# A change to a kernel

A Trainium2 kernel in raw Bass. Each change is traced through the code before it is run; then its result is given, and at the end why.

## The inputs

From the reference program:

~~~python
D_MODEL = 1024
BATCH = 1
SEQ = 512
DEPTH = 2
DEC_BATCH = 8
DEC_SEQ = 16
PAST_LEN = 128
CHUNK = 64
Q_BLOCK = 128
N_EVEN = (DEPTH + 1) // 2
N_ODD = DEPTH // 2
D_FF = ((8 * D_MODEL // 3 + 127) // 128) * 128
EPS = 1e-6
NEG_INF = -1e30
LRU_W = D_MODEL // 2
LRU_BLOCKS = 8
LRU_BLOCK = LRU_W // LRU_BLOCKS
LRU_C = 8.0
CONV_W = 4
FOX_HEADS = 8
FOX_DH = (D_MODEL // 2) // FOX_HEADS
FOX_W = FOX_HEADS * FOX_DH
EVEN_MIX_W = LRU_W + FOX_W
EVEN_PROJ = 2 * LRU_W + 3 * FOX_W + FOX_HEADS
DIFF_HEADS = 8
DIFF_DH = D_MODEL // (2 * DIFF_HEADS)
DIFF_W = DIFF_HEADS * 2 * DIFF_DH
ROT_DIM = DIFF_DH // 4
ROPE_THETA = 500000.0
kernel_name = 'streaming_hybrid_rglru_fox_diffattn_step'
_drawn_inputs = setup_inputs
def setup_inputs(seed: int = 0) -> dict:
    key = jax.random.key(seed)
    ks = jax.random.split(key, 24)
    nrm = jax.random.normal
    f32 = jnp.float32
    u = jax.random.uniform(ks[18], (N_EVEN, LRU_W), f32, 0.9, 0.999)
    s = u ** (1.0 / LRU_C)
    return {
        'x_prompt': nrm(ks[0], (BATCH, SEQ, D_MODEL), f32),
        'x_sample': nrm(ks[1], (DEC_BATCH, DEC_SEQ, D_MODEL), f32),
        'cache_fox_k': nrm(ks[2], (N_EVEN, DEC_BATCH, PAST_LEN, FOX_HEADS, FOX_DH), f32),
        'cache_fox_v': nrm(ks[3], (N_EVEN, DEC_BATCH, PAST_LEN, FOX_HEADS, FOX_DH), f32),
        'cache_fox_logf': jax.nn.log_sigmoid(2.0 + 0.5 * nrm(ks[4], (N_EVEN, DEC_BATCH, PAST_LEN, FOX_HEADS), f32)),
        'state_lru_h': 0.5 * nrm(ks[5], (N_EVEN, DEC_BATCH, LRU_W), f32),
        'state_lru_conv': nrm(ks[6], (N_EVEN, DEC_BATCH, CONV_W - 1, LRU_W), f32),
        'cache_diff_k': nrm(ks[7], (N_ODD, DEC_BATCH, PAST_LEN, DIFF_HEADS, 2 * DIFF_DH), f32),
        'cache_diff_v': nrm(ks[8], (N_ODD, DEC_BATCH, PAST_LEN, DIFF_HEADS, 2 * DIFF_DH), f32),
        'norm_g': 1.0 + 0.05 * nrm(ks[9], (DEPTH, 6, D_MODEL), f32),
        'w_ffn_in': nrm(ks[10], (DEPTH, 2, D_MODEL, 2 * D_FF), f32) * D_MODEL ** -0.5,
        'w_ffn_out': nrm(ks[11], (DEPTH, 2, D_FF, D_MODEL), f32) * D_FF ** -0.5,
        'w_in_even': nrm(ks[12], (N_EVEN, D_MODEL, EVEN_PROJ), f32) * D_MODEL ** -0.5,
        'b_fox_f': 2.0 + 0.5 * nrm(ks[13], (N_EVEN, FOX_HEADS), f32),
        'lru_conv_w': nrm(ks[14], (N_EVEN, CONV_W, LRU_W), f32) * CONV_W ** -0.5,
        'lru_conv_b': 0.01 * nrm(ks[15], (N_EVEN, LRU_W), f32),
        'lru_w_gates': nrm(ks[16], (N_EVEN, LRU_BLOCKS, LRU_BLOCK, 2 * LRU_BLOCK), f32) * LRU_BLOCK ** -0.5,
        'lru_b_gates': 0.01 * nrm(ks[17], (N_EVEN, LRU_BLOCKS, 2 * LRU_BLOCK), f32),
        'lru_lambda': jnp.log(s) - jnp.log1p(-s),
        'w_out_even': nrm(ks[19], (N_EVEN, EVEN_MIX_W, D_MODEL), f32) * EVEN_MIX_W ** -0.5,
        'w_in_odd': nrm(ks[20], (N_ODD, D_MODEL, 3 * DIFF_W), f32) * D_MODEL ** -0.5,
        'diff_lambda': 0.1 * nrm(ks[21], (N_ODD, 4, DIFF_DH), f32),
        'diff_subln_g': 1.0 + 0.05 * nrm(ks[22], (N_ODD, 2 * DIFF_DH), f32),
        'w_out_odd': nrm(ks[23], (N_ODD, DIFF_W, D_MODEL), f32) * DIFF_W ** -0.5,
    }
def setup_inputs(seed=0):
    import zlib
    import numpy as np
    out = dict(_drawn_inputs(seed))
    spreads = {}
    factors = {'lru_b_gates': 8.0}
    for name, (base, spread) in spreads.items():
        noise = np.random.default_rng([zlib.crc32(name.encode()), seed]).standard_normal(out[name].shape)
        drawn = base * np.exp(spread * noise) if base else spread * noise
        out[name] = jnp.asarray(drawn.astype(out[name].dtype))
    for name, factor in factors.items():
        out[name] = (out[name] * factor).astype(out[name].dtype)
    return out
~~~

## The kernel

This version passes the check below. Parts that the changes do not touch are left out, as marked.

~~~python
from contextlib import ExitStack
import concourse.bass as bass
from concourse import mybir
F32 = mybir.dt.float32
F32R = mybir.dt.float32r
ACT = mybir.ActivationFunctionType
ALU = mybir.AluOpType
AX = mybir.AxisListType
P = 128
EPS = 1e-6
D = 1024
KD = D // P
SEQ = 512
NS, TS = 8, 16
PAST = 128
TOK = SEQ + NS * TS
NT = TOK // P
# ... lines 18 to 24 stand in the diff
DH = 64
CW = 4
UP = CW - 1 + SEQ
US = CW - 1 + TS
# ... lines 29 to 32 left out
BW = 512
SLOT = BW + TOK
C_ID, C_UT, C_ONE, C_SL, C_NT, C_NC, C_UB = (i * P for i in (0, 1, 2, 5, 6, 7, 8))
# ... lines 36 to 38 left out
C_ALL = C_NS + TS
R_BUF, R_H0, R_CW, R_CB, R_LAM, R_BR, R_BI = 0, 24, 32, 36, 37, 38, 39
R_ALL = 40
UNITS = {}
# ... lines 43 to 46 left out
    UNITS[_name] = _at
    _at += _n
RESULT = [(UNITS[_n], KD if _n[1] == "O" else KF) for _n in ("B0", "EO", "B1", "B2", "OO", "B3")]
CHUNKS = {"A0": 0, "EG": KF, "A1": KF + CL, "A2": 2 * KF + CL, "A3": 3 * KF + CL}
XT = {"pre0": 0, "pre1": 5, "yE": 10, "pre2": 15, "pre3": 20, "pre4": 25, "yO": 30, "pre5": 35}
# ... lines 52 to 55 left out
def build_trunk(nc, a, o):
    ctx = ExitStack()
    with ctx:
        def sb(name, shape, dt=F32):
            return ctx.enter_context(nc.sbuf_tensor(name, shape, dt))
        def sem(name):
            return ctx.enter_context(nc.semaphore(name))
        x = sb("x", [P, NT, D])
        tok = sb("tok", [P, NT, D])
        xT_hi = sb("xT_hi", [P, KD, TOK], F32R)
        xT_lo = sb("xT_lo", [P, KD, TOK], F32R)
        raw = sb("raw", [P, 4, D])
        w_hi = sb("w_hi", [P, 2, SLOT], F32R)
        w_lo = sb("w_lo", [P, 2, SLOT], F32R)
        gain = sb("gain", [P, 2, D])
        arena = sb("arena", [P, 3 * NT * D])
        att = sb("att", [P, 3456])
        scratch = sb("scratch", [P, D])
        con = sb("con", [P, C_ALL])
        par = sb("par", [P, CL, R_ALL])
        small = sb("small", [P, 512])
        ps = ctx.enter_context(nc.psum_tensor("ps", [P, 8, 512], F32))
        psf = ps[:, :, :].rearrange("p b n -> p (b n)")
# ... lines 79 to 97 left out
        bfb = small[:, 136:144]
        lsz, lst1, lst2, lst3 = (small[:, 144 + 44 * i:188 + 44 * i] for i in range(4))
# ... lines 100 to 107 left out
        lo_done = sem("lo_done")
        used = sem("used")
        a_mm = sem("a_mm")
        silu_done = sem("silu_done")
        h_done = sem("h_done")
        m_mm = sem("m_mm")
        m_out = sem("m_out")
# ... lines 115 to 120 left out
        xt_ps = sem("xt_ps")
        xt_hi, xt_lo = sem("xt_hi"), sem("xt_lo")
        vs, ss_, gs = sem("vector_step"), sem("scalar_step"), sem("pool_step")
        t_mm, t_out = sem("t_mm"), sem("t_out")
# ... lines 125 to 131 stand in the diff
        e_abs, e_exp = sem("e_abs"), sem("e_exp")
        cq_mm, cq_done = sem("cq_mm"), sem("cq_done")
        conv_done, gate_mm = sem("conv_done"), sem("gate_mm")
        r_done, i_done, a_done, t_done = sem("r_done"), sem("i_done"), sem("a_done"), sem("t_done")
# ... lines 136 to 152 left out
        pt_mm, pt_done, pv_mm, o_done = sem("pt_mm"), sem("pt_done"), sem("pv_mm"), sem("o_done")
# ... lines 154 to 156 left out
        gate = view(arena, CL * UW, CL, TOK)
        at = CL * UW + CL * TOK
        vE = view(arena, at, NT, LW)
        qTE = view(arena, at + NT * LW, CL, TOK)
        kTE = view(arena, at + 2 * NT * LW, CL, TOK)
        at += 3 * NT * LW
        w_gate = view(arena, at, CL, 2, P)
# ... lines 164 to 171 stand in the diff
        hl_rows = view(arena, at + 488, LW)
        prow = view(att, 0, LW)
        wf_raw = view(att, LW, KD, NH)
        lam_in = view(att, 576, 4, DH)
# ... lines 176 to 181 stand in the diff
        kTO = view(arena, 2 * NT * D, KD, TOK)
        rot = [view(att, 640 * i, NT, 2 * NH, 8) for i in range(4)]
        sub_g = gain[:, 0, 0:P]
        negc = view(scratch, 0, 2, 512)
        stE = view(att, 0, 3, 512)
        ptE = view(att, 2048, 2, 4, P)
        pO = view(att, 0, 3, 2, 512)
        ptO = gain[:, 1, :].rearrange("p (a b c) -> p a b c", a=2, b=4)
        kts = [view(att, 1152 * i, KD, PAST + TS) for i in range(2)]
# ... lines 191 to 196 left out
        def bank(b, n=512, at=0):
            return ps[:, b, at:at + n]
        def out_bank(n, t):
            return (5 * n + t) % 8
        def sp_unit(sp, u, it, src):
            if it is not None or u >= 4:
                sp.wait_ge(lo_done, (u - 3) + 4 * it if it is not None else u - 3)
            dst = raw[:, u % 4, 0:src.shape[-1]] if len(src.shape) == 2 else \
                raw[:, u % 4, :].rearrange("p (k n) -> p k n", n=P)
            sp.dma_start(dst, src).then_inc(raw_in[u % 4], 16)
        def sp_pairs(sp, name, w, stride, pairs):
            u0 = UNITS[name]
# ... lines 209 to 236 left out
        def sp_caches(sp, odd):
            w = (1 + odd) * 512
            kc, vc = (a["cache_diff_k"], a["cache_diff_v"]) if odd else (a["cache_fox_k"], a["cache_fox_v"])
            for s in range(NS):
                if s == 0:
                    sp.wait_ge(lo_done, UNITS["OO"] if odd else UNITS["EO"])
# ... lines 243 to 250 left out
        def _(sp):
# ... lines 252 to 266 left out
            for t in range(NT):
                sp.wait_ge(x_done, 5 * 5 + t + 1)
                dst = o["y_prompt"][0, t * P:(t + 1) * P, :] if t < NP else \
                    o["y_sample"].rearrange("s t d -> (s t) d")
                sp.dma_start(dst, x[:, t, :]).then_inc(out_sem, 16)
            sp.wait_ge(out_sem, 16 * NT)
        def act_hi(act, u, it, n):
            act.wait_ge(raw_in[u % 4], 16 * (u // 4 + 1) + (0 if it is None else 16 * it))
            if it is not None or u >= 2:
                act.wait_ge(used, u - 1 if it is None else (u - 1) + 4 * it)
            return nc.scalar.activation(w_hi[:, u % 2, 0:n], raw[:, u % 4, 0:n], ACT.Copy)
        def dve_lo(dve, u, it, n):
            dve.wait_ge(hi_done, u + 1 if it is None else (u + 1) + 4 * it)
# ... lines 280 to 284 left out
        def act_hi_b(act, u, it, k):
            act_hi(act, u, it, BW)
            nc.scalar.activation(w_hi[:, u % 2, BW:SLOT], at_chunk(k, it), ACT.Copy).then_inc(hi_done, 1)
        def dve_lo_b(dve, u, it, k):
            dve_lo(dve, u, it, BW)
            nc.vector.tensor_tensor(w_lo[:, u % 2, BW:SLOT], at_chunk(k, it),
                                    w_hi[:, u % 2, BW:SLOT].bitcast(F32), ALU.subtract).then_inc(lo_done, 1)
        def reg(base, it, per):
            return base if it is None else base + it * per
        def half_ready(eng, u0, c0, c, it, which, half):
            if half == 0:
                eng.wait_ge(a_mm, reg(2 * (c0 + c) + which + 1, it, 4))
            else:
                eng.wait_ge(used, reg(u0 + 2 * c + which + 1, it, 4))
        FFN_A = ["A0", "A1", "A2", "A3"]
        def act_ffn(act, f, tail):
            u0, c0, b0 = UNITS["A%d" % f], CHUNKS["A%d" % f], UNITS["B%d" % f]
            def gate_half(c, it, half):
                w = HALVES[half][1]
                half_ready(act, u0, c0, c, it, 0, half)
                if it is not None or c0 + c > 0:
                    act.wait_ge(h_done, reg(2 * (c0 + c - 1) + half + 1, it, 4))
                nc.scalar.activation(silu[:, half, 0:w], bank(4 * (c % 2) + half, w), ACT.Silu).then_inc(silu_done, 1)
            def chunk(c, it):
                act_hi(act, u0 + 2 * c + 2, it, D).then_inc(hi_done, 1)
                gate_half(c, it, 0)
                gate_half(c, it, 1)
                act_hi(act, u0 + 2 * c + 3, it, D).then_inc(hi_done, 1)
# ... lines 313 to 322 left out
            act.wait_ge(h_done, 2 * (c0 + KF))
# ... lines 324 to 337 left out
        def dve_ffn(dve, f):
            u0, c0, b0 = UNITS["A%d" % f], CHUNKS["A%d" % f], UNITS["B%d" % f]
            def hidden_half(c, it, half):
                at0, w = HALVES[half]
                half_ready(dve, u0, c0, c, it, 1, half)
                dve.wait_ge(silu_done, reg(2 * (f * KF + c) + half + 1, it, 4))
                dst = hid[:, c, at0:at0 + w] if it is None else \
                    hid[:, bass.ds(it * 2 + c, 1), at0:at0 + w].rearrange("p a n -> p (a n)")
                nc.vector.tensor_tensor(dst, silu[:, half, 0:w], bank(4 * (c % 2) + 2 + half, w),
                                        ALU.mult).then_inc(h_done, 1)
            def chunk(c, it):
                dve_lo(dve, u0 + 2 * c + 2, it, D).then_inc(lo_done, 1)
                hidden_half(c, it, 0)
                hidden_half(c, it, 1)
                dve_lo(dve, u0 + 2 * c + 3, it, D).then_inc(lo_done, 1)
# ... lines 353 to 362 left out
            dve.wait_ge(h_done, 2 * (c0 + KF))
            for k in range(1, 4):
                dve_lo_b(dve, b0 + k, None, k)
            with dve.Fori(1, KF // 4, 1) as it:
                for k in range(4):
                    dve_lo_b(dve, b0 + k, it, k)
            for k in range(4 * (KF // 4), KF):
                dve_lo_b(dve, b0 + k, None, k)
            for k in range(2):
                dve_lo_b(dve, b0 + KF + k, None, k)
# ... lines 373 to 400 stand in the diff
                chunk(1, it)
        def pe_row_unit(pe, u, it, k, lhs, banks, start, stop, before=None, done=None):
            pe.wait_ge(lo_done, reg(u + 1, it, 2))
            wh, wl = w_hi[:, u % 2, 0:BW], w_lo[:, u % 2, 0:BW]
            for t in range(NT):
                if before:
                    before(t)
                xh, xl = lhs(u, k, t)
                dst = bank(banks[t])
                nc.tensor.matmul(dst, xl, wh, start=start, stop=False)
                nc.tensor.matmul(dst, xh, wl, start=False, stop=False)
                mm = nc.tensor.matmul(dst, xh, wh, start=False, stop=stop)
# ... lines 413 to 418 stand in the diff
        def xt_lhs(u, k, t):
            return xT_hi[:, k, t * P:(t + 1) * P], xT_lo[:, k, t * P:(t + 1) * P]
        def pe_ffn_out(pe, f, p):
            b0, c_end = UNITS["B%d" % f], CHUNKS["A%d" % f] + KF
            for n in range(2):
                banks = [out_bank(n, t) for t in range(NT)]
                u = b0 + n * KF
                def free(t):
                    if n == 0 and t in (0, 4):
                        pe.wait_ge(h_done, 2 * c_end - (2 if t == 0 else 0))
                    if n == 1 and banks[t] < 5:
                        pe.wait_ge(m_out, 10 * p + banks[t] + 1)
                pe_row_unit(pe, u, None, 0, slot_lhs, banks, True, False, before=free)
                pe_row_unit(pe, u + 1, None, 1, slot_lhs, banks, False, False)
# ... lines 433 to 440 stand in the diff
                    act.wait_ge(m_mm, 4 * (2 * p + n) + t + 1)
                else:
                    act.wait_ge(used, RESULT[p][0] + RESULT[p][1] * (n + 1))
                nc.scalar.activation(tok[:, t, n * BW:(n + 1) * BW], bank(out_bank(n, t)), ACT.Copy).then_inc(m_out, 1)
        last_square = []
        def act_norm(act, p, nxt=None):
            def square_after(done, count):
# ... lines 448 to 450 left out
            def sq_m(t):
                act_result(act, p, 1, [t])
                act.wait_ge(m_out, 10 * p + 5 + t + 1)
# ... lines 454 to 475 left out
        def pool_norm(pool, p):
            def inv(t, src, dst, ready, count, done):
                pool.wait_ge(ready, count)
                nc.gpsimd.tensor_scalar(vtmp[:, t:t + 1], src[:, t:t + 1], 1.0 / D, EPS, ALU.mult, ALU.add).then_inc(gs, 1)
                pool_count[0] += 1
                pool.wait_ge(gs, pool_count[0])
                nc.gpsimd.tensor_tensor(dst[:, t:t + 1], vtmp[:, t:t + 1], nhalf, ALU.pow).then_inc(done, 1)
# ... lines 483 to 487 left out
        def dve_norm(dve, p, nxt=None):
            def post(t):
# ... lines 490 to 494 left out
                nc.vector.scalar_tensor_tensor(x[:, t, :], tok[:, t, :], STEP[p], x[:, t, :],
                                               ALU.mult, ALU.add).then_inc(x_done, 1)
            def pre(t):
# ... lines 498 to 502 left out
            for t in range(NT + 2):
                if t < NT and p >= 0:
                    post(t)
                if p < 5:
                    if 1 <= t <= NT:
                        pre(t - 1)
                    if t >= 2:
                        dve_xt(dve, "pre%d" % (p + 1), t - 2, t - 2)
# ... lines 511 to 518 stand in the diff
                pe.wait_ge(tok_ready, READY[name] + j + 1)
# ... lines 520 to 538 stand in the diff
                pool.wait_ge(x_done, 5 * p)
            if p == 4:
                pool.wait_ge(tok_ready, READY["yO"] + NT)
            pool.dma_start(gain[:, 0, :], a["norm_g"][GAIN_POST[p][0], GAIN_POST[p][1]].partition_broadcast(P))\
                .then_inc(gpost_in, 16)
        def pool_gain_pre(pool, p):
            if p:
                pool.wait_ge(tok_ready, READY["pre%d" % (p - 1)] + NT)
# ... lines 547 to 551 left out
        def link(dve, ins):
            vcount[0] += 1
            ins.then_inc(vs, 1)
            dve.wait_ge(vs, vcount[0])
# ... lines 556 to 559 left out
        def pe_blocks(pe, name, first, blocks, t0, start=None, between=None):
            def one(b, it):
                def free(t):
                    if start and it is None and b == 0:
                        start(t)
                    elif t0 or b or it is not None:
                        pe.wait_ge(t_out, reg(t0 + 5 * (b - 1) + t + 1, it, 5))
                for k in range(KD):
                    u = UNITS[name] + (first + b) * KD + k
                    pe.wait_ge(lo_done, reg(u + 1, it, KD))
                    wh, wl = w_hi[:, u % 2, 0:BW], w_lo[:, u % 2, 0:BW]
                    for t in range(NT):
                        if k == 0:
                            free(t)
                        xh, xl = xt_lhs(u, k, t)
# ... lines 575 to 579 left out
                    mm.then_inc(used, 1)
# ... lines 581 to 589 left out
        def act_blocks(act, name, dests, t0, scales, before):
            for b in range(len(dests)):
                for k in range(2, KD + (2 if b + 1 < len(dests) else 0)):
                    act_hi(act, UNITS[name] + b * KD + k, None, BW).then_inc(hi_done, 1)
                before(b)
                act_block_out(act, name, b, dests[b], t0, scales[b])
        def act_block_out(act, name, b, dest, t0, scale):
            for t in range(NT):
                if t < NT - 1:
                    act.wait_ge(t_mm, 4 * (t0 // 5 + b) + t + 1)
                else:
                    act.wait_ge(used, UNITS[name] + (b + 1) * KD)
                nc.scalar.activation(dest(t), bank(t), ACT.Copy, scale=scale).then_inc(t_out, 1)
        def dve_units(dve, u0, count):
            with dve.Fori(0, count // 4, 1) as it:
                for j in range(4):
                    dve_lo(dve, u0 + j, it, BW).then_inc(lo_done, 1)
            for j in range(4 * (count // 4), count):
                dve_lo(dve, u0 + j, None, BW).then_inc(lo_done, 1)
# ... lines 609 to 614 left out
        def dve_tr(dve, i, dst):
            dve.wait_ge(tr_mm, i + 1)
            nc.vector.tensor_copy(dst, bank(5 + i % 2).rearrange("p (c n) -> p c n", n=P)).then_inc(tr_out, 1)
        def pe_mix_out(pe, name, p, y):
            for n in range(2):
                banks = [out_bank(n, t) for t in range(NT)]
                def free(t):
                    if n == 0 and t == 0:
                        pe.wait_ge(xt_lo, XT[y] + NT)
                        if y == "yE":
# ... lines 625 to 634 stand in the diff
                act_hi(act, u0 + i, None, BW).then_inc(hi_done, 1)
            act_result(act, p, 0)
            for i in range(KD + 2, 2 * KD):
                act_hi(act, u0 + i, None, BW).then_inc(hi_done, 1)
# ... lines 639 to 703 left out
        def act_sample(act, odd):
            kT, v, n = kv(odd)
            sp_, sat = s_sp[odd], s_sat[odd]
            for s in range(NS + 1):
                g = NS * odd + s
                if s < NS:
# ... lines 710 to 714 left out
                    nc.scalar.activation(kts[s % 2][:, 0:n, 0:PAST], psf[:, 0:n * P].rearrange("p (c t) -> p c t", t=PAST),
                                         ACT.Copy).then_inc(kt_done, 1)
# ... lines 717 to 723 left out
                if s:
# ... lines 725 to 728 left out
                    nc.scalar.activation(sat, bank(7, 2 * P).rearrange("p (j n) -> p j n", j=2),
                                         ACT.Copy).then_inc(sat_done, 1)
        def dve_sample(dve, odd):
# ... lines 732 to 812 left out
            dst = tok[:, NP, :] if odd else tok[:, NP, LW:D]
# ... lines 814 to 818 left out
        NSTEP = NP * NH
# ... lines 820 to 880 left out
        def act_prompt(act, odd):
            st = steps(odd)
            g0 = NSTEP * odd
            for j in range(NSTEP + 2):
# ... lines 885 to 909 left out
                if j >= 2:
# ... lines 911 to 917 left out
                    nc.scalar.activation(pt, bank((4 if odd else 2) + n % 2, w).rearrange("p (k n) -> p k n", n=P),
                                         ACT.Copy).then_inc(pt_done, 1)
        def dve_prompt(dve, odd):
            st = steps(odd)
            g0 = NSTEP * odd
            def scores(n, i, h):
# ... lines 924 to 938 left out
                nc.vector.scalar_tensor_tensor(s_t[:, 0:w], bank(sc_bank(n, odd), w), cq[:, i, h:h + 1],
                                               negc[:, h % 2, 0:w], ALU.add, ALU.add).then_inc(s_read, 1)
# ... lines 941 to 944 left out
            def combine(n, i, h):
# ... lines 946 to 954 left out
                nc.vector.scalar_tensor_tensor(p1, p1, rinv[:, 0, r], p2, ALU.mult, ALU.add).then_inc(c_done, 1)
            def out(n, i, h):
                g = g0 + n
                dve.wait_ge(pv_mm, g + 1)
                if odd:
                    nc.vector.tensor_copy(tok[:, i, h * P:(h + 1) * P], bank(6 + n % 2, P)).then_inc(o_done, 1)
                else:
                    dve.wait_ge(c_done, g + 1)
                    nc.vector.tensor_scalar(tok[:, i, LW + h * DH:LW + (h + 1) * DH], bank(4 + n % 2, DH),
                                            rinv[:, 0, n % 4:n % 4 + 1], None, ALU.mult).then_inc(o_done, 1)
# ... lines 965 to 975 left out
        def dve_subnorm(dve, t):
            if t < NP:
                dve.wait_ge(o_done, NSTEP + (t + 1) * NH)
# ... lines 979 to 985 left out
            nc.vector.tensor_reduce(s_ss, sq.rearrange("p (h d) -> p h d", d=P), AX.X, ALU.add).then_inc(sq_done, 1)
# ... lines 987 to 996 left out
        def dve_even_pairs(dve):
            u0, c0 = UNITS["EG"], CHUNKS["EG"]
# ... lines 999 to 1002 left out
            for c in range(CL):
                n = D if c + 1 < CL else BW
                dve_lo(dve, u0 + 2 * c + 2, None, n).then_inc(lo_done, 1)
                for half in range(2):
                    at0, w = HALVES[half]
# ... lines 1008 to 1013 left out
                for half in range(2):
                    at0, w = HALVES[half]
                    half_ready(dve, u0, c0, c, None, 1, half)
                    nc.vector.tensor_copy(gate[:, c, at0:at0 + w], bank(4 * (c % 2) + 2 + half, w)).then_inc(h_done, 1)
                dve_lo(dve, u0 + 2 * c + 3, None, n).then_inc(lo_done, 1)
                dve.wait_ge(h_done, 2 * (c0 + c + 1))
                dve_conv(dve, c)
                if c == CL - 1:
                    dve_lo(dve, UNITS["ET"] + 2, None, BW).then_inc(lo_done, 1)
                dve_gelu(dve, c)
        def act_even_pairs(act):
            for c in range(CL):
                n = D if c + 1 < CL else BW
                for j in range(2):
                    act_hi(act, UNITS["EG"] + 2 * c + 2 + j, None, n).then_inc(hi_done, 1)
                if c:
                    act_gelu(act, c - 1)
            act_hi(act, UNITS["ET"] + 2, None, BW).then_inc(hi_done, 1)
# ... lines 1032 to 1045 stand in the diff
                for b in range(i + 1):
                    mm = nc.tensor.matmul(bank(7, NH, 64 + i * NH), con[:, C_UT:C_UT + P] if b == i else ones,
# ... lines 1048 to 1057 stand in the diff
            dve.wait_ge(e_exp, 1)
            link(dve, nc.vector.tensor_scalar(lst1, lst2, 2.0, None, ALU.add))
            link(dve, nc.vector.reciprocal(lst1, lst1))
            link(dve, nc.vector.tensor_tensor(lst1, lst2, lst1, ALU.mult))
            link(dve, nc.vector.tensor_tensor(lst3, lst1, lst1, ALU.mult))
            link(dve, nc.vector.tensor_scalar(lst2, lst3, 1.0 / 17, None, ALU.mult))
            for k in range(15, 1, -2):
                link(dve, nc.vector.scalar_tensor_tensor(lst2, lst2, 1.0 / k, lst3, ALU.add, ALU.mult))
            nc.vector.tensor_scalar(lst3, lsz, 0.0, None, ALU.min)
            link(dve, nc.vector.scalar_tensor_tensor(lst2, lst2, 1.0, lst1, ALU.add, ALU.mult))
            link(dve, nc.vector.scalar_tensor_tensor(ls_all, lst2, -2.0, lst3, ALU.mult, ALU.add))
# ... lines 1069 to 1075 stand in the diff
            cp, cs = conv_u[:, c, 0:SEQ], samples(conv_u[:, c, :])
            w0, b0 = par[:, c, R_CW:R_CW + 1], par[:, c, R_CB:R_CB + 1]
            nc.vector.tensor_scalar(cp, up, w0, b0, ALU.mult, ALU.add)
            link(dve, nc.vector.tensor_scalar(cs, us, w0, b0, ALU.mult, ALU.add))
            for j in range(1, CW):
                up, us = lru_u(c, j)
                wj = par[:, c, R_CW + j:R_CW + j + 1]
                nc.vector.scalar_tensor_tensor(cp, up, wj, cp, ALU.mult, ALU.add)
# ... lines 1084 to 1092 left out
        def act_gelu(act, c):
            act.wait_ge(gz_done, c + 1)
            nc.scalar.activation(gelu_g[:, c, :], gelu_g[:, c, :], ACT.Sigmoid, scale=1.5957691216057308).then_inc(gs_done, 1)
        def pe_gates(pe, c):
            pe.wait_ge(conv_done, c + 1)
            if c == 0:
                pe.wait_ge(wg_in, 64)
                pe.wait_ge(e_abs, 1)
            else:
                pe.wait_ge(i_done, c)
            for j, cut in ((0, 512), (1, P)):
                lo_at, hi_at = ((5, 0), (6, 0)) if j == 0 else ((6, 512 - P), (7, 0))
                nc.tensor.matmul(bank(lo_at[0], cut, lo_at[1]), w_gate[:, c, j, :], conv_u[:, c, 0:cut], start=True, stop=True)
                mm = nc.tensor.matmul(bank(hi_at[0], TOK - cut, hi_at[1]), w_gate[:, c, j, :], conv_u[:, c, cut:TOK],
                                      start=True, stop=True)
            mm.then_inc(gate_mm, 1)
# ... lines 1109 to 1114 stand in the diff
            if m == K_AT:
                pe.wait_ge(i_done, CL)
                pe_cumulate(pe)
                pe.wait_ge(t_out, 5)
                for t in range(NT):
                    pe_tr(pe, t, tok[:, t, LW:D])
# ... lines 1121 to 1124 left out
        def act_lru(act, c, step):
# ... lines 1126 to 1133 left out
            elif step == 1:
                act.wait_ge(r_done, c + 1)
                if c == 0:
                    act.wait_ge(logf_done, 1)
                nc.scalar.activation(t_c, r_c, ACT.Tanh, scale=cl_t[:, c:c + 1]).then_inc(t_done, 1)
                act.wait_ge(t_done, c + 1)
                nc.scalar.activation(r_c, r_c, ACT.Exp, scale=cl_a[:, c:c + 1]).then_inc(a_done, 1)
            else:
# ... lines 1142 to 1153 stand in the diff
                for c in range(CL):
                    for step in range(3):
                        if LRU_AT[c][step] == m:
                            act_lru(act, c, step)
            act_block_out(act, "ET", 2, dests[2][0], 0, dests[2][1])
            act.wait_ge(ya_done, CL)
# ... lines 1160 to 1168 stand in the diff
                            dve_lru(dve, c, step)
                if m == K_AT + 2:
                    dve.wait_ge(cq_mm, 1)
                    nc.vector.tensor_copy(cq, bank(7, NP * NH, 64).rearrange("p (t h) -> p t h", h=NH)).then_inc(cq_done, 1)
# ... lines 1173 to 1178 left out
            nc.vector.tensor_tensor(xT_lo[:, 0:CL, :], gate, xT_hi[:, 0:CL, :].bitcast(F32),
                                    ALU.subtract).then_inc(lru_end, 1)
        def dve_lru(dve, c, step):
# ... lines 1182 to 1201 left out
            else:
# ... lines 1203 to 1208 left out
                nc.vector.tensor_copy(hl[:, c, 1:9].unsqueeze(2), samples(t_c)[:, :, TS - 1:TS]).then_inc(hl_ready, 1)
# ... lines 1210 to 1215 left out
        def rope(dve, k):
# ... lines 1217 to 1224 left out
            nc.vector.tensor_tensor(x1, rot[0], rot[1], ALU.subtract)
            nc.vector.tensor_tensor(x2, rot[2], rot[3], ALU.add).then_inc(rope_done, 1)
        def tile_of(t, n):
            return t[:, :, n * P:(n + 1) * P]
        A, E, O = (lambda f: (UNITS["A%d" % f], D)), (UNITS["EG"], D), (UNITS["OT"], BW)
        @block.scalar
        def _(act):
            act.dma_start(con[:, :], a["consts"]).then_inc(con_in, 16)
# ... lines 1233 to 1239 stand in the diff
            act_even_pairs(act)
            act_even_blocks(act)
            act_sample(act, 0)
            act.wait_ge(hl_ps, 1)
            nc.scalar.activation(hl_rows[0:64, :], ps[0:64, 7, :], ACT.Copy).then_inc(hl_copied, 1)
# ... lines 1245 to 1270 left out
        def _(dve):
            dve.wait_ge(par_in, 16 * 9)
            link(dve, nc.vector.tensor_tensor(lam_pr, lam_in[:, 0:4:2, :], lam_in[:, 1:4:2, :], ALU.mult))
            nc.vector.tensor_reduce(lamc[:, 0:2], lam_pr, AX.X, ALU.add).then_inc(lam_sum, 1)
            dve.wait_ge(lam_exp, 1)
            link(dve, nc.vector.tensor_tensor(lamc[:, 0:1], lamc[:, 2:3], lamc[:, 3:4], ALU.subtract))
# ... lines 1277 to 1283 stand in the diff
            dve_ffn(dve, 0)
            dve_norm(dve, 0, E)
            dve_even_pairs(dve)
# ... lines 1287 to 1320 left out
        def _(pe):
            pe.wait_ge(con_in, 16)
            pe.wait_ge(par_in, 16 * 9)
            for c in range(CL):
# ... lines 1325 to 1339 stand in the diff
            pe_sample(pe, 0)
            pe_last_rows(pe)
            pe_prompt(pe, 0)
            pe.wait_ge(o_done, NSTEP)
# ... lines 1344 to 1356 stand in the diff
                for j in range(2):
                    pe_tr(pe, 10 + 2 * t + j, tok[:, t, j * BW:(j + 1) * BW])
            pe_blocks(pe, "OT", 3, 3, 30)
            pe.wait_ge(rope_done, 2)
            for t in range(NT):
                for j in range(2):
                    pe_tr(pe, 20 + 2 * t + j, tok[:, t, j * BW:(j + 1) * BW])
# ... lines 1364 to 1373 stand in the diff
            rows = [(R_BUF, 24, a["state_lru_conv"][0].rearrange("s j c -> (s j) c")),
                    (R_H0, NS, a["state_lru_h"][0]), (R_CW, CW, a["lru_conv_w"][0]),
                    (R_CB, 1, a["lru_conv_b"]), (R_LAM, 1, a["lru_lambda"])]
# ... lines 1377 to 1380 left out
            pool.dma_start(wf_raw, a["w_in_even"][0].rearrange("(k p) n -> p k n", p=P)[:, :, 2 * LW + 3 * LW:])\
                .then_inc(par_in, 16)
            pool.dma_start(bfb, a["b_fox_f"][0].partition_broadcast(P)).then_inc(par_in, 16)
# ... lines 1384 to 1395 left out
            pool.wait_ge(lo_done, UNITS["EG"])
# ... lines 1397 to 1405 left out
            def store(name, tile, done):
                pool.dma_start(o["p_" + name][0, 0].rearrange("(t p) h d -> p t (h d)", p=P), tile[:, 0:NP, :])\
                    .then_inc(done, 16)
                pool.dma_start(o["s_" + name][0].rearrange("s t h d -> (s t) (h d)"), tile[:, NP, :]).then_inc(done, 16)
# ... lines 1410 to 1413 left out
            pool.wait_ge(logf_done, 1)
# ... lines 1415 to 1417 left out
            for name, r, n, form in [("p_lru_h", 0, 1, None), ("s_lru_h", 1, NS, None),
                                     ("p_lru_conv", 9, 3, "s j c -> (s j) c"), ("s_lru_conv", 12, 24, "s j c -> (s j) c")]:
                dst = o[name][0]
                pool.dma_start(dst.rearrange(form) if form else dst, hl_rows[r:r + n, :]).then_inc(out_sem2, 16)
# ... lines 1422 to 1435 left out
            for k in range(NT):
                pool.wait_ge(sq_done, k + 1)
                nc.gpsimd.tensor_scalar(s_ss, s_ss, 1.0 / P, EPS, ALU.mult, ALU.add).then_inc(gs, 1)
                pool_count[0] += 1
                pool.wait_ge(gs, pool_count[0])
                nc.gpsimd.tensor_tensor(s_rs, s_ss, nhalf.to_broadcast([P, NH]), ALU.pow).then_inc(srs_done, 1)
# ... lines 1442 to 1489 left out
~~~

## The check

Each version is built for the chip and then run in the instruction-level simulator with its race detector on. The run must end, and the outputs must be finite and agree with the reference within bounds. A version can fail by a data race, a semaphore race, a deadlock, NaN or inf, wrong values, a read of memory that it has not written, or a refusal by the build. The simulator fills memory that was never written with NaN and refuses most reads of bytes that still belong to an earlier tile. The race detector takes semaphore waits and drains, with what follows from them, as order. Queue order serves between TensorE's matmuls and transposes, except in the row-tile case below; on another engine it does not order a compute instruction's write after an earlier compute instruction's read, whatever the distance. It also counts as data races, when nothing orders them, two engines on one PSUM bank and 32-partition quadrant, reads included; two matmuls from different row tiles of one tiling mode into one bank and quadrant; and two Pool instructions in which different Q7 cores both read or both write the same 16 partitions, the cores being counted from each operand's start partition. A wait on an engine's compute instruction covers its earlier compute instructions. Most reads of SBUF or PSUM bytes last written under another tensor's name are refused, padding included.

## Change 1, to the kernel above

~~~diff
--- before.py
+++ after.py
@@ -18,7 +18,7 @@
 NP = SEQ // P
 FF = 2816
 KF = FF // P
-HALVES = [(0, 384), (384, 256)]
+HALVES = [(0, 256), (256, 384)]
 LW = 512
 CL = LW // P
 NH = 8
@@ -125,7 +125,8 @@
         tr_mm, tr_out = sem("tr_mm"), sem("tr_out")
         rope_done = sem("rope_done")
         k_out, v_out = sem("k_out"), sem("v_out")
-        f_mm, logf_done = sem("f_mm"), sem("logf_done")
+        f_mm, f_out, ft_mm = sem("f_mm"), sem("f_out"), sem("ft_mm")
+        logf_done = sem("logf_done")
         par_ps, par_done = sem("par_ps"), sem("par_done")
         wg_in = sem("wg_in")
         wf_hi_done, wf_lo_done = sem("wf_hi_done"), sem("wf_lo_done")
@@ -164,8 +165,7 @@
         at += 2 * CL * P
         lfp = view(arena, at, NS, NH)
         prod = view(arena, at + 64, P)
-        wf_hi = sb("wf_hi", [P, KD, NH], F32R)
-        wf_lo = sb("wf_lo", [P, KD, NH], F32R)
+        wf = sb("wf", [P, KD, 2 * NH], F32R)
         nlb = view(arena, at + 192, P)
         lfp_b = view(arena, at + 320, P)
         lgn = view(arena, at + 448, NT, NH)
@@ -176,6 +176,7 @@
         lam_pr = view(att, 832, 2, DH)
         conv_u, gelu_g = kTE, qTE
         r_c, i_c, t_c = (view(att, TOK * i, TOK) for i in range(3))
+        f_rows = att[0:2 * NH, 3 * TOK:4 * TOK]
         hl = view(scratch, LW, CL, P)
         vO = view(arena, 0, NT, D)
         qTO = view(arena, NT * D, KD, TOK)
@@ -373,28 +374,41 @@
             with dve.Fori(0, KF // 4, 1) as it:
                 for k in range(4):
                     dve_lo_b(dve, b0 + KF + 2 + k, it, k + 2)
-        def pe_pairs(pe, name, xt, chunks):
+        def pe_norm(pe, p, tiles=range(NT)):
+            for t in tiles:
+                if t == 1 and p:
+                    pe.wait_ge(m_out, 10 * (p - 1) + 8)
+                pe_xt(pe, "pre%d" % p, t, t)
+        def pe_pairs(pe, name, p, chunks):
             u0, c0 = UNITS[name], CHUNKS[name]
+            def product(c, it, which, half):
+                u = u0 + 2 * c + which
+                at0, w = HALVES[half]
+                if half == 0:
+                    pe.wait_ge(lo_done, reg(u + 1, it, 4))
+                if which == 0 and (it is not None or c0 + c >= 2):
+                    pe.wait_ge(h_done, reg(2 * (c0 + c - 2) + half + 1, it, 4))
+                dst = bank(4 * (c % 2) + 2 * which + half, w)
+                for k in range(KD):
+                    wh = w_hi[:, u % 2, k * P:(k + 1) * P]
+                    wl = w_lo[:, u % 2, k * P:(k + 1) * P]
+                    xh, xl = xT_hi[:, k, at0:at0 + w], xT_lo[:, k, at0:at0 + w]
+                    nc.tensor.matmul(dst, wl, xh, start=(k == 0), stop=False)
+                    nc.tensor.matmul(dst, wh, xl, start=False, stop=False)
+                    mm = nc.tensor.matmul(dst, wh, xh, start=False, stop=(k == KD - 1))
+                mm.then_inc((a_mm, used)[half], 1)
             def chunk(c, it):
                 for which in range(2):
-                    u = u0 + 2 * c + which
-                    pe.wait_ge(lo_done, reg(u + 1, it, 4))
                     for half in range(2):
-                        at0, w = HALVES[half]
-                        if it is None and c == 0 and which == 0:
-                            pe.wait_ge(xt_lo, xt + (3, 5)[half])
-                        if which == 0 and (it is not None or c0 + c >= 2):
-                            pe.wait_ge(h_done, reg(2 * (c0 + c - 2) + half + 1, it, 4))
-                        dst = bank(4 * (c % 2) + 2 * which + half, w)
-                        for k in range(KD):
-                            wh = w_hi[:, u % 2, k * P:(k + 1) * P]
-                            wl = w_lo[:, u % 2, k * P:(k + 1) * P]
-                            xh, xl = xT_hi[:, k, at0:at0 + w], xT_lo[:, k, at0:at0 + w]
-                            nc.tensor.matmul(dst, wl, xh, start=(k == 0), stop=False)
-                            nc.tensor.matmul(dst, wh, xl, start=False, stop=False)
-                            mm = nc.tensor.matmul(dst, wh, xh, start=False, stop=(k == KD - 1))
-                        mm.then_inc((a_mm, used)[half], 1)
-            chunk(0, None)
+                        product(c, it, which, half)
+            pe_norm(pe, p, range(0, 3))
+            pe.wait_ge(xt_lo, XT["pre%d" % p] + 2)
+            product(0, None, 0, 0)
+            pe_norm(pe, p, range(3, 5))
+            product(0, None, 1, 0)
+            pe.wait_ge(xt_lo, XT["pre%d" % p] + NT)
+            product(0, None, 0, 1)
+            product(0, None, 1, 1)
             chunk(1, None)
             with pe.Fori(1, chunks // 2, 1) as it:
                 chunk(0, it)
@@ -413,6 +427,20 @@
                 if done is not None and t < NT - 1:
                     mm.then_inc(done, 1)
             mm.then_inc(used, 1)
+        def pe_last_units(pe, u, k, lhs, banks):
+            pe.wait_ge(lo_done, u + 2)
+            for t in range(NT):
+                dst = bank(banks[t])
+                for j in range(2):
+                    wh, wl = w_hi[:, (u + j) % 2, 0:BW], w_lo[:, (u + j) % 2, 0:BW]
+                    xh, xl = lhs(u + j, k + j, t)
+                    nc.tensor.matmul(dst, xl, wh, start=False, stop=False)
+                    nc.tensor.matmul(dst, xh, wl, start=False, stop=False)
+                    mm = nc.tensor.matmul(dst, xh, wh, start=False, stop=(j == 1))
+                    if t == NT - 1:
+                        mm.then_inc(used, 1)
+                    elif j == 1:
+                        mm.then_inc(m_mm, 1)
         def slot_lhs(u, k, t):
             at0 = BW + t * P
             return w_hi[:, u % 2, at0:at0 + P], w_lo[:, u % 2, at0:at0 + P]
@@ -433,8 +461,11 @@
                 with pe.Fori(1, KF // 2 - 1, 1) as it:
                     pe_row_unit(pe, u, it, 0, slot_lhs, banks, False, False)
                     pe_row_unit(pe, u + 1, it, 1, slot_lhs, banks, False, False)
-                pe_row_unit(pe, u + KF - 2, None, 0, slot_lhs, banks, False, False)
-                pe_row_unit(pe, u + KF - 1, None, 1, slot_lhs, banks, False, True, done=m_mm)
+                if n == 0:
+                    pe_row_unit(pe, u + KF - 2, None, 0, slot_lhs, banks, False, False)
+                    pe_row_unit(pe, u + KF - 1, None, 1, slot_lhs, banks, False, True, done=m_mm)
+                else:
+                    pe_last_units(pe, u + KF - 2, 0, slot_lhs, banks)
         def act_result(act, p, n, tiles=range(NT)):
             for t in tiles:
                 if t < NT - 1:
@@ -511,8 +542,8 @@
                 if t == 3 and nxt:
                     for u in range(nxt[0], nxt[0] + 2):
                         dve_lo(dve, u, None, nxt[1]).then_inc(lo_done, 1)
-        def xt_bank(i):
-            return (2 + 2 * (i % 2)) * 512
+        def xt_bank(j):
+            return (4 + 2 * (j % 2)) * 512
         def pe_xt(pe, name, j, t, c0=0):
             i = XT[name] + j
             if name in READY:
@@ -520,19 +551,19 @@
             if i >= 2:
                 pe.wait_ge(xt_lo, i - 1)
             for c in range(c0, KD):
-                mm = nc.tensor.transpose(psf[:, xt_bank(i) + c * P:xt_bank(i) + (c + 1) * P],
+                mm = nc.tensor.transpose(psf[:, xt_bank(j) + c * P:xt_bank(j) + (c + 1) * P],
                                          tok[:, t, c * P:(c + 1) * P], ident)
             mm.then_inc(xt_ps, 1)
-        def xt_src(i, c0):
-            return psf[:, xt_bank(i) + c0 * P:xt_bank(i) + D].rearrange("p (c n) -> p c n", n=P)
+        def xt_src(j, c0):
+            return psf[:, xt_bank(j) + c0 * P:xt_bank(j) + D].rearrange("p (c n) -> p c n", n=P)
         def act_xt(act, name, j, t, c0=0):
             i = XT[name] + j
             act.wait_ge(xt_ps, i + 1)
-            nc.scalar.activation(xT_hi[:, c0:KD, t * P:(t + 1) * P], xt_src(i, c0), ACT.Copy).then_inc(xt_hi, 1)
+            nc.scalar.activation(xT_hi[:, c0:KD, t * P:(t + 1) * P], xt_src(j, c0), ACT.Copy).then_inc(xt_hi, 1)
         def dve_xt(dve, name, j, t, c0=0):
             i = XT[name] + j
             dve.wait_ge(xt_hi, i + 1)
-            nc.vector.tensor_tensor(xT_lo[:, c0:KD, t * P:(t + 1) * P], xt_src(i, c0),
+            nc.vector.tensor_tensor(xT_lo[:, c0:KD, t * P:(t + 1) * P], xt_src(j, c0),
                                     xT_hi[:, c0:KD, t * P:(t + 1) * P].bitcast(F32), ALU.subtract).then_inc(xt_lo, 1)
         def pool_gain_post(pool, p):
             if p:
@@ -625,10 +656,11 @@
                             pe.wait_ge(lru_end, 1)
                     if n == 1 and banks[t] < 5:
                         pe.wait_ge(m_out, 10 * p + banks[t] + 1)
-                for k in range(KD):
+                for k in range(KD - 2 * n):
                     u = UNITS[name] + n * KD + k
                     pe_row_unit(pe, u, None, k, xt_lhs, banks, k == 0, k == KD - 1,
                                 before=free if k == 0 else None, done=m_mm if k == KD - 1 else None)
+            pe_last_units(pe, UNITS[name] + 2 * KD - 2, KD - 2, xt_lhs, banks)
         def act_mix_out(act, name, p):
             u0 = UNITS[name]
             for i in range(KD + 2):
@@ -1032,14 +1064,22 @@
             act_gelu(act, CL - 1)
         def pe_forget(pe):
             pe.wait_ge(wf_lo_done, 1)
+            for half, (at0, w) in enumerate(HALVES):
+                for k in range(KD):
+                    for j, xt in enumerate((xT_lo, xT_hi)):
+                        mm = nc.tensor.matmul(ps[0:2 * NH, 5 + half, 0:w], wf[:, k, :], xt[:, k, at0:at0 + w],
+                                              start=(k == 0 and j == 0), stop=(k == KD - 1 and j == 1))
+            mm.then_inc(f_mm, 1)
+        def act_forget(act):
+            act.wait_ge(f_mm, 1)
+            for half, (at0, w) in enumerate(HALVES):
+                nc.scalar.activation(f_rows[:, at0:at0 + w], ps[0:2 * NH, 5 + half, 0:w], ACT.Copy).then_inc(f_out, 1)
+        def pe_forget_turn(pe):
+            pe.wait_ge(f_out, 2)
             for t in range(NT):
-                for k in range(KD):
-                    xh, xl = xt_lhs(0, k, t)
-                    dst = bank(7, NH, t * NH)
-                    nc.tensor.matmul(dst, xl, wf_hi[:, k, :], start=(k == 0), stop=False)
-                    nc.tensor.matmul(dst, xh, wf_lo[:, k, :], start=False, stop=False)
-                    mm = nc.tensor.matmul(dst, xh, wf_hi[:, k, :], start=False, stop=(k == KD - 1))
-            mm.then_inc(f_mm, 1)
+                mm = nc.tensor.transpose(bank(7, 2 * NH, t * 2 * NH), f_rows[:, t * P:(t + 1) * P],
+                                         con[0:2 * NH, C_ID:C_ID + 2 * NH])
+            mm.then_inc(ft_mm, 1)
         def pe_cumulate(pe):
             pe.wait_ge(logf_done, 1)
             for i in range(NP):
@@ -1048,10 +1088,11 @@
                                           lgf[:, b, :], start=(b == 0), stop=(b == i))
             mm.then_inc(cq_mm, 1)
         def dve_forget(dve):
-            dve.wait_ge(f_mm, 1)
-            nc.vector.tensor_tensor(lsz[:, 0:NT * NH].rearrange("p (t h) -> p t h", h=NH),
-                                    bank(7, NT * NH).rearrange("p (t h) -> p t h", h=NH),
-                                    bfb.unsqueeze(1).to_broadcast([P, NT, NH]), ALU.add)
+            dve.wait_ge(ft_mm, 1)
+            logits = lsz[:, 0:NT * NH].rearrange("p (t h) -> p t h", h=NH)
+            parts = bank(7, NT * 2 * NH).rearrange("p (t j h) -> p t j h", j=2, h=NH)
+            link(dve, nc.vector.tensor_tensor(logits, parts[:, :, 1, :], bfb.unsqueeze(1).to_broadcast([P, NT, NH]), ALU.add))
+            nc.vector.tensor_tensor(logits, logits, parts[:, :, 0, :], ALU.add)
             link(dve, nc.vector.tensor_copy(lsz[:, NT * NH:].unsqueeze(2), par[:, :, R_LAM:R_LAM + 1]))
             link(dve, nc.vector.tensor_scalar(lst1, lsz, -1.0, None, ALU.mult))
             nc.vector.tensor_tensor(lst1, lsz, lst1, ALU.max).then_inc(e_abs, 1)
@@ -1069,7 +1110,7 @@
             nc.vector.tensor_scalar(cl_a, ls_all[:, NT * NH:], 8.0, None, ALU.mult)
             nc.vector.tensor_scalar(cl_t, ls_all[:, NT * NH:], -8.0, None, ALU.mult)
             nc.vector.tensor_scalar(lgn, lgf, -1.0, None, ALU.mult).then_inc(logf_done, 1)
-        LRU_AT = [(3, 4, 5), (6, 7, 10), (11, 12, 13), (14, 15, 18)]
+        LRU_AT = [(4, 5, 6), (7, 10, 11), (12, 13, 14), (15, 18, 19)]
         K_AT, Q_AT = 20, 22
         def dve_conv(dve, c):
             up, us = lru_u(c, 0)
@@ -1109,6 +1150,8 @@
         def pe_between(pe, m):
             if m == 0:
                 pe_forget(pe)
+            if m == 1:
+                pe_forget_turn(pe)
             for c in range(CL):
                 if m == LRU_AT[c][0] - 2:
                     pe_gates(pe, c)
@@ -1142,12 +1185,14 @@
                 act.wait_ge(m2_done, c + 1)
                 nc.scalar.activation(t_c, t_c, ACT.Sqrt).then_inc(m_done, 1)
         def act_even_blocks(act):
-            act.wait_ge(e_abs, 1)
-            nc.scalar.activation(lst2, lst1, ACT.Exp, scale=-1.0).then_inc(e_exp, 1)
+            act_forget(act)
             dests = [(lambda t: tok[:, t, LW:D], 1.0), (lambda t: tok[:, t, 0:LW], DH ** -0.5),
                      (lambda t: vE[:, t, :], 1.0)]
             for m in range(3, 3 * KD):
                 act_hi(act, UNITS["ET"] + m, None, BW).then_inc(hi_done, 1)
+                if m == 3:
+                    act.wait_ge(e_abs, 1)
+                    nc.scalar.activation(lst2, lst1, ACT.Exp, scale=-1.0).then_inc(e_exp, 1)
                 if m % KD == 1 and m > KD:
                     b = m // KD - 1
                     act_block_out(act, "ET", b, dests[b][0], 0, dests[b][1])
@@ -1160,9 +1205,10 @@
             nc.scalar.activation(xT_hi[:, 0:CL, :], gate, ACT.Copy).then_inc(ya_hi, 1)
         def dve_even_blocks(dve):
             link(dve, nc.vector.memset(hl, 0.0))
-            dve_forget(dve)
             for m in range(3, 3 * KD):
                 dve_lo(dve, UNITS["ET"] + m, None, BW).then_inc(lo_done, 1)
+                if m == 3:
+                    dve_forget(dve)
                 for c in range(CL):
                     for step in range(3):
                         if LRU_AT[c][step] == m:
@@ -1233,7 +1279,7 @@
             act.wait_ge(par_in, 16 * 9)
             act.wait_ge(lam_sum, 1)
             nc.scalar.activation(lamc[:, 2:4], lamc[:, 0:2], ACT.Exp).then_inc(lam_exp, 1)
-            nc.scalar.activation(wf_hi[:, :, :], wf_raw, ACT.Copy).then_inc(wf_hi_done, 1)
+            nc.scalar.activation(wf[:, :, 0:NH], wf_raw, ACT.Copy).then_inc(wf_hi_done, 1)
             act_norm(act, -1, A(0))
             act_ffn(act, 0, 0)
             act_norm(act, 0, E)
@@ -1277,7 +1323,7 @@
             link(dve, nc.vector.tensor_scalar(lamc[:, 0:1], lamc[:, 0:1], LAM_INIT, None, ALU.add))
             nc.vector.tensor_scalar(lamc[:, 1:2], lamc[:, 0:1], -1.0, None, ALU.mult)
             dve.wait_ge(wf_hi_done, 1)
-            nc.vector.tensor_tensor(wf_lo[:, :, :], wf_raw, wf_hi[:, :, :].bitcast(F32), ALU.subtract).then_inc(wf_lo_done, 1)
+            nc.vector.tensor_tensor(wf[:, :, NH:], wf_raw, wf[:, :, 0:NH].bitcast(F32), ALU.subtract).then_inc(wf_lo_done, 1)
             dve.wait_ge(par_ps, 1)
             nc.vector.tensor_copy(par[:, :, :], bank(7, CL * R_ALL).rearrange("p (c r) -> p c r", r=R_ALL)).then_inc(par_done, 1)
             dve_norm(dve, -1, A(0))
@@ -1325,15 +1371,10 @@
                 mm = nc.tensor.transpose(bank(7, R_ALL, c * R_ALL), prow[0:R_ALL, c * P:(c + 1) * P],
                                          con[0:R_ALL, C_ID:C_ID + R_ALL])
             mm.then_inc(par_ps, 1)
-            def norm(p):
-                for t in range(NT):
-                    pe_xt(pe, "pre%d" % p, t, t)
-            norm(0)
             pe.wait_ge(par_done, 1)
-            pe_pairs(pe, "A0", XT["pre0"], KF)
+            pe_pairs(pe, "A0", 0, KF)
             pe_ffn_out(pe, 0, 0)
-            norm(1)
-            pe_pairs(pe, "EG", XT["pre1"], CL)
+            pe_pairs(pe, "EG", 1, CL)
             pe_blocks(pe, "ET", 0, 3, 0,
                       lambda t: pe.wait_ge(h_done, 2 * (CHUNKS["EG"] + CL) - (0 if t == 4 else 2)),
                       lambda m: pe_between(pe, m))
@@ -1344,13 +1385,11 @@
             for t in range(NT):
                 pe_xt(pe, "yE", t, t, CL)
             pe_mix_out(pe, "EO", 1, "yE")
-            norm(2)
-            pe_pairs(pe, "A1", XT["pre2"], KF)
+            pe_pairs(pe, "A1", 2, KF)
             pe_ffn_out(pe, 1, 2)
-            norm(3)
-            pe_pairs(pe, "A2", XT["pre3"], KF)
+            pe_pairs(pe, "A2", 3, KF)
             pe_ffn_out(pe, 2, 3)
-            norm(4)
+            pe_norm(pe, 4)
             pe_blocks(pe, "OT", 0, 3, 15, lambda t: pe.wait_ge(xt_lo, XT["pre4"] + NT))
             pe.wait_ge(rope_done, 1)
             for t in range(NT):
@@ -1364,10 +1403,11 @@
             pe_sample(pe, 1)
             pe_prompt(pe, 1)
             for j in range(NT):
+                if j == 1:
+                    pe.wait_ge(o_done, 2 * NSTEP)
                 pe_xt(pe, "yO", j, (j + NP) % NT)
             pe_mix_out(pe, "OO", 4, "yO")
-            norm(5)
-            pe_pairs(pe, "A3", XT["pre5"], KF)
+            pe_pairs(pe, "A3", 5, KF)
             pe_ffn_out(pe, 3, 5)
         @block.gpsimd
         def _(pool):
~~~

### Trace

1. Hunks in order.
   - `HALVES` becomes 256 then 384 tokens.
   - Semaphores `f_out` and `ft_mm` are added.
   - `wf` [P,8,16] replaces `wf_hi` and `wf_lo`.
   - `f_rows` is att[0:16, 1920:2560].
   - `pe_norm` is merged into `pe_pairs`, whose first chunk is reordered.
   - `pe_last_units` runs the last two units tile by tile (`used`, `m_mm`), in the FFN and mix outputs.
   - `xt_bank(j)` uses banks 4-5 or 6-7 by the parity of j.
   - Forget logits go through banks 5 and 6, ACT, a transpose into bank 7, then DVE.
   - `LRU_AT` shifts; `e_abs` and `dve_forget` move to m == 3.
   - `yO` waits for `o_done` at j == 1.

2. Banks of the norm transposes after a result. `out_bank` gives 0..4 for n=0 and 5,6,7,0,1 for n=1. Does j=0 (banks 4,5) overwrite unread results? Its `tok_ready` needs `post(0)`, which needs tile 0's n=1 result, so m_out has reached 10(p-1)+6. ACT counts in order, so banks 4 and 5 are read. For j=1 (banks 6,7), `pe.wait_ge(m_out, 10 * (p - 1) + 8)` covers n=1 t=1,2. The values are 8, 18, 28, 38, 48, matching results 0..4. Could this block ACT? It needs `sq_m(2)`; `act_xt` of tile 0 needs only the already issued transpose, so no cycle is visible (ACT's loop is left out).

3. Parity across phases. j=4 and the next phase's j=0 both use banks 4-5, and `pe.wait_ge(xt_lo, i - 1)` does not cover the immediately preceding transpose. Each phase, however, is followed by a full wait: `xt_lo, XT[...] + NT` in `pe_pairs`, in `pe_mix_out`, or in the OT start. Closed there. Within a phase, j=2 waits for XT+1, so j=0 is read; j=4 waits for XT+3.

4. First product. (0,0) half 0 writes bank 0, last holding n=1 t=3. `xt_lo >= XT+2` comes from DVE iteration t=3, where `post(3)` runs before `dve_xt` of tile 1; `post(3)` needs tile 3's result, so m_out is at least +9. Tiles 0 and 1 are exactly tokens 0..255. Product (1, half 0) uses bank 2, read long before. (0, half 1) uses bank 1, n=1 t=4, after xt_lo +5, later than `post(4)`. Half 1 reads tokens 256..639, tiles 2..4, all converted. Chunk 1 takes banks 4..7 after the same wait. For A0, bank 7 held parameters; `pe.wait_ge(par_done, 1)` now stands before the transposes.

5. Is there a cycle? PE issues transposes 0,1,2, then waits for xt_lo XT+2 and lo_done u0+1. DVE makes both in iteration 3 and then needs transpose 2, already issued. Transposes 3 and 4 precede product (1, half 0). The `a_mm` order is which 0 then which 1; `used` the same; `half_ready` counts are unchanged. ACT's u0+2 waits for used u0+1, which product (0, half 1) gives without needing the gate read.

6. `pe_last_units`. It waits `lo_done, u + 2`. ACT loads unit L when used reaches L-1, meaning units through L-2 are finished, which PE has done; no cycle. Slots differ by parity. At t=4, j=0 increments used for L-1 after all its matmuls, and j=1 for L. Four `m_mm` increments come from t=0..3. For the mix, n=1 runs k=0..5, then k=6,7; start is True only at k=0, stop only at j=1. Five banks hold separate groups, and `start=False` adds correctly.

7. Forget weights. `wf[:, :, 0:NH]` is written by ACT, then `wf[:, :, NH:]` by DVE after `wf_hi_done`; PE waits `wf_lo_done`. Rows 0..7 are hi·x and rows 8..15 lo·x, with x = lo + hi. Output is 16 partitions, 256 and 384 columns, within one bank each. Banks 5 and 6 held EG chunk 3; the t=4 start wait for all `h_done` precedes `between(0)`.

8. `f_rows`. Do columns 1920..2559 overlap live data? r_c, i_c, t_c end at 1920, and prow, wf_raw, lam_in end before 960. kts[1] reaches 2304 only after ACT passed `e_abs`, which follows `ft_mm`. ACT writes all 640 columns; PE waits `f_out, 2`. The transposes have K=16 with a 16×16 identity, landing at bank 7 columns 16t..16t+15. DVE adds parts 1 with the bias under a link, then parts 0; one PSUM input each. The second add is unlinked, but the next link on the `lsz` tail covers it before `lst1` reads `lsz`.

9. Forget ordering. PE: unit 0, forget, unit 1, turn, unit 2, gates(0) on `e_abs`. ACT: `f_mm`, two copies, act_hi of ET+3 (used ET+2, given by unit 1), `e_abs`, exp. DVE: lo of ET+3, `ft_mm`, `e_abs`, `e_exp`. ACT's earlier ET+2 needs only unit 0, and `act_gelu(CL - 1)` needs DVE work that follows that conversion. No cycle. Gates write banks 5,6 after `f_out` 2 and bank 7 after `e_abs`, which follows both DVE reads.

10. LRU schedule. Gates at m = 2, 5, 10, 13; steps (4,5,6), (7,10,11), (12,13,14), (15,18,19). Block outputs stand at 9 and 17. Each channel's last step precedes the next first step, so r_c is not overlapped on ACT's or DVE's list. PE at m=5 needs i_done 1: ACT reaches m=5 with used ET+4, available. At m=13, i_done 3 comes from m=12 or 13, needing at most unit 11. K_AT=20 comes after 19.

11. yE and yO. yE uses only banks 5 and 7 (c0=4), after `o_done, NSTEP`; hl rows in bank 7 were read by ACT before act_prompt, whose `pt_done` PE has waited on. For yO j=0, banks 4,5 are the odd `pt` banks, read by ACT before the pv products. Banks 6,7 hold pv outputs; `pe.wait_ge(o_done, 2 * NSTEP)` precedes j=1. The odd `sc_bank` is left out; its scores are read before pt can exist.

12. What of the new widths in unseen users? The EG prompt/sample copies (1008-1013) are left out, as is silu's shape. The printed users take `at0, w` from HALVES, and no printed line fixes 384.

13. No fault is found. The riskiest access is product (0, half 0) into bank 0 while late results drain; it is closed by `pe.wait_ge(xt_lo, XT["pre%d" % p] + 2)` through `post(3)`. Remaining doubt lies in the hidden HALVES users. The forecast is that the check passes.

Verdict before the run: it passes the check (chance of passing: 82 in 100).

### Result

The version passed the check.

## Why change 1 passed

A near version failed with a data race:

~~~text
PsumBankConflict: PSUM bank conflict (core 0): PE WRITE(ps) and the earlier Activation READ(ps) both use PSUM bank 7, partitions 0-31, and nothing orders them: the earlier instruction is Activation instruction #200 and engine PE is only synchronized with Activation instructions through #199.
Prior Instruction I-1819 : ACT Activation wait:S[m_mm]>=7 out=[dt.float32@tok_set+2560:[[5120, 128], [1, 512]]] in=[dt.float32@ps_set+3584:[[4096, 128], [1, 512]], 0, 1, 0] func=ActivationFunctionType.Copy  update:S[m_out]++1
[cut]
~~~

From that version to this one:

~~~diff
--- before.py
+++ after.py
@@ -377,4 +377,6 @@
         def pe_norm(pe, p, tiles=range(NT)):
             for t in tiles:
+                if t == 1 and p:
+                    pe.wait_ge(m_out, 10 * (p - 1) + 8)
                 pe_xt(pe, "pre%d" % p, t, t)
         def pe_pairs(pe, name, p, chunks):
@@ -541,6 +543,6 @@
                     for u in range(nxt[0], nxt[0] + 2):
                         dve_lo(dve, u, None, nxt[1]).then_inc(lo_done, 1)
-        def xt_bank(i):
-            return (4 + 2 * (i % 2)) * 512
+        def xt_bank(j):
+            return (4 + 2 * (j % 2)) * 512
         def pe_xt(pe, name, j, t, c0=0):
             i = XT[name] + j
@@ -550,17 +552,17 @@
                 pe.wait_ge(xt_lo, i - 1)
             for c in range(c0, KD):
-                mm = nc.tensor.transpose(psf[:, xt_bank(i) + c * P:xt_bank(i) + (c + 1) * P],
+                mm = nc.tensor.transpose(psf[:, xt_bank(j) + c * P:xt_bank(j) + (c + 1) * P],
                                          tok[:, t, c * P:(c + 1) * P], ident)
             mm.then_inc(xt_ps, 1)
-        def xt_src(i, c0):
-            return psf[:, xt_bank(i) + c0 * P:xt_bank(i) + D].rearrange("p (c n) -> p c n", n=P)
+        def xt_src(j, c0):
+            return psf[:, xt_bank(j) + c0 * P:xt_bank(j) + D].rearrange("p (c n) -> p c n", n=P)
         def act_xt(act, name, j, t, c0=0):
             i = XT[name] + j
             act.wait_ge(xt_ps, i + 1)
-            nc.scalar.activation(xT_hi[:, c0:KD, t * P:(t + 1) * P], xt_src(i, c0), ACT.Copy).then_inc(xt_hi, 1)
+            nc.scalar.activation(xT_hi[:, c0:KD, t * P:(t + 1) * P], xt_src(j, c0), ACT.Copy).then_inc(xt_hi, 1)
         def dve_xt(dve, name, j, t, c0=0):
             i = XT[name] + j
             dve.wait_ge(xt_hi, i + 1)
-            nc.vector.tensor_tensor(xT_lo[:, c0:KD, t * P:(t + 1) * P], xt_src(i, c0),
+            nc.vector.tensor_tensor(xT_lo[:, c0:KD, t * P:(t + 1) * P], xt_src(j, c0),
                                     xT_hi[:, c0:KD, t * P:(t + 1) * P].bitcast(F32), ALU.subtract).then_inc(xt_lo, 1)
         def pool_gain_post(pool, p):
@@ -1402,4 +1404,6 @@
             pe_prompt(pe, 1)
             for j in range(NT):
+                if j == 1:
+                    pe.wait_ge(o_done, 2 * NSTEP)
                 pe_xt(pe, "yO", j, (j + NP) % NT)
             pe_mix_out(pe, "OO", 4, "yO")
~~~

The weakest place is the norm transposes that write banks 4 to 7 while ACT is still draining an output product. For n=1, `out_bank` puts tiles 0, 1 and 2 in banks 5, 6 and 7.

The near version chose banks by `i = XT[name] + j`. For `pre1`, j=0 gives i=5, so banks 6 and 7. The message's ACT read waits `S[m_mm]>=7`, which is 4·(2·0+1)+2+1: result 0, n=1, tile 2. Its source offset 3584 is 7·512, bank 7. PE was synchronized only through ACT #199, while this read is #200. The PE instruction is cut; it is likely the transpose of tile 0 for `pre1`.

Now, for the norm transposes, `xt_bank(j)` always sends tile 0 to banks 4 and 5. Its normalised data exists only after tile 0's n=1 result, so both banks have been read. Tile 1 goes to banks 6 and 7 behind `pe.wait_ge(m_out, 10 * (p - 1) + 8)`: five n=0 copies plus three n=1 copies, the third being bank 7. Parity by j without this wait was not run.

The deciding rule comes from the message and the stated check: two engines on one bank and quadrant need an order. The PSUM skill page agrees that such an overlap is an error on trn2, at any address in the bank.

The trace in hindsight. The forecast was right. Step 2 decided it: it matched tile 0 to banks 4 and 5, tile 1 to banks 6 and 7, and recounted the wait as 8, 18, 28, 38, 48. 

Step 2 left `act_norm`'s loop open, steps 8 and 9 trusted unprinted code around their lines, step 10 relied on the unprinted first LRU step, and step 11 on the unprinted `sc_bank` and `pt_done` wait. The pass settles for the check the doubt of step 12 about users of `HALVES` and the width of `silu`.

To carry over. When scratch transposes move to PSUM banks that an earlier product still drains, work out for each phase which tile sits in each bank. Then check that the waits before the first write count past that tile's read, especially where the bank depends on a running index's parity.
